# A change to a kernel

A Trainium2 kernel in raw Bass. Each change is traced through the code before it is run; then its result is given, and at the end why.

## The inputs

From the reference program:

~~~python
D_MODEL = 1024
BATCH = 1
SEQ = 256
DEPTH = 2
N_Q_HEADS = 8
N_KV_HEADS = 2
HEAD_DIM = 64
Q_GROUP = N_Q_HEADS // N_KV_HEADS
WINDOW = 128
BLOCK = 128
ROPE_THETA = 500000.0
ROT_DIM = HEAD_DIM // 4
ATTN_WIDTH = N_Q_HEADS * HEAD_DIM
KV_WIDTH = N_KV_HEADS * HEAD_DIM
NEG_INF = -1e30
CONV_WIDTH = D_MODEL // 2
CONV_K = 3
SSM_WIDTH = D_MODEL // 2
SSM_GROUP = 16
SSM_GROUPS = SSM_WIDTH // SSM_GROUP
SSM_STATE = 64
DT_MIN = 1e-3
DT_MAX = 1e-1
N_BRANCH = 3
GATE_WIDTH = N_BRANCH * D_MODEL
FFN_HIDDEN = -(-8 * D_MODEL // (3 * 256)) * 256
NORM_EPS = 1e-6
IN_SIZES = (ATTN_WIDTH, KV_WIDTH, KV_WIDTH, CONV_WIDTH, CONV_WIDTH, CONV_WIDTH, SSM_WIDTH, GATE_WIDTH)
IN_COLS = sum(IN_SIZES)
IN_SPLITS = tuple(int(v) for v in np.cumsum(IN_SIZES)[:-1])
EPS = 1e-6
CHUNK = 128
RET_HEADS = 4
RET_DK = 256
RET_DV = 512
RET_QK = RET_HEADS * RET_DK
RET_V = RET_HEADS * RET_DV
ROPE_BASE = 10000.0
SSD_INNER = 2 * D_MODEL
SSD_HEADDIM = 64
SSD_GROUPS = 4
SSD_STATE = 128
def setup_inputs(seed=0):
    out = dict(first_inputs(seed))
    for name, value in second_inputs(seed + 1).items():
        if name != "x":
            out[name + "_2"] = value
    return out
def setup_inputs(seed=0):
    import zlib
    import numpy as np
    out = dict(_drawn_inputs(seed))
    spreads = {}
    factors = {'b_gate': 5.222,
     'attn_sinks': 2.931,
     'ssm_a_re': 8.0,
     'ssm_b_re': 3.067,
     'ssm_b_im': 3.123,
     'ssm_c_re': 3.103,
     'ssm_c_im': 3.126,
     'conv_b_2': 2.879,
     'd_skip_2': 5.741,
     'ssd_norm_w_2': 3.835,
     'norm_ffn_w_2': 2.796,
     'final_norm_w_2': 2.89}
    for name, (base, spread) in spreads.items():
        noise = np.random.default_rng([zlib.crc32(name.encode()), seed]).standard_normal(out[name].shape)
        drawn = base * np.exp(spread * noise) if base else spread * noise
        out[name] = __import__('jax').numpy.asarray(drawn.astype(out[name].dtype))
    for name, factor in factors.items():
        out[name] = (out[name] * factor).astype(out[name].dtype)
    return out
~~~

## The kernel

This version passes the check below. Parts that the changes do not touch are left out, as marked.

~~~python
from contextlib import ExitStack
import concourse.bass as bass
from concourse import mybir
ALU = mybir.AluOpType
ACT = mybir.ActivationFunctionType
AX_X = mybir.AxisListType.X
F32 = mybir.dt.float32
F32R = mybir.dt.float32r
BF16 = mybir.dt.bfloat16
P = 128
T = 256
D = 1024
KD = D // P
DEPTH = 2
EPS = 1e-6
SLAB = 1024
RING = 4
# ... lines 18 to 23 stand in the diff
ROPE_BANKS = 2, 3, 0
N1 = 512 // P
STEP = 4
CH = T // STEP
PAIRS = 16
PC = 32
# ... lines 30 to 35 left out
WO_S, WO_T, FI_S2, FI_T2, FO_S2, FO_T2 = 136, 120, 144, 128, 188, 172
S2, T2 = 212, 180
TOTAL = DEPTH * (S1 + S2)
# ... lines 39 to 41 left out
SH, SP_, SG = 32, 64, 4
# ... lines 43 to 167 left out
def tasks2():
    after = {0: ("mean",), 1: ("roots",), 2: ("tok",), 3: ("h", 0), 4: ("h", 1), 5: ("h", 2), 6: ("h", 3), 7: ("lows",),
             8: ("plain",), 9: ("moved",), 10: ("dt",), 11: ("dt_copy",), 12: ("dt_rows",), 13: ("softplus",)}
# ... lines 171 to 199 left out
    after = {}
# ... lines 201 to 217 left out
    after.setdefault(Z_SLOTS[-1] + 1, []).append(("z_low", NI - 1))
# ... lines 219 to 221 left out
P_N = max(P1_N, P2_N)
P_FIRST = 2 * KD
C1_FIRST = C1["rope_c"][0]
# ... lines 225 to 247 stand in the diff
        root = place("root", [P, T])
        rinv = place("rinv", [P, T])
# ... lines 250 to 270 stand in the diff
        vrow = in_arena("vrow", 33792, [P, 2, P])
        prob = in_arena("prob", 34816, [P, HEADS, TRI])
# ... lines 273 to 275 left out
        cab = in_arena("cab", 71680, [P, 2, PAIRS, PC])
# ... lines 277 to 294 left out
        bt = in_arena("bt", 55296, [P, 2, PAIRS, P])
        bs = [in_arena("bs_re", 16384, [P, PAIRS, STEP, PC]), in_arena("bs_im", 91136, [P, PAIRS, STEP, PC])]
# ... lines 297 to 304 stand in the diff
        soft = place("soft", [P, 10, 2, HEADS], at=work_at + 4096)
        qt = in_arena("qt", 0, [P, 2 * RH, T])
# ... lines 307 to 349 left out
        def con1(name):
            return c1[:, C1[name][0]:C1[name][1]]
        def con2(name):
            return c2[:, C2[name][0]:C2[name][1]]
        acc = [ctx.enter_context(nc.psum_tensor(f"acc{i}", [P, 512], F32)) for i in range(4)]
        mid = [ctx.enter_context(nc.psum_tensor(f"mid{i}", [P, 512], F32)) for i in range(4)]
        def sem(name):
            return ctx.enter_context(nc.semaphore(name))
        landed = [sem(f"landed{i}") for i in range(RING)]
        hi_done = sem("hi_done")
        lo_v = sem("lo_v")
        used = sem("used")
# ... lines 362 to 365 left out
        x_in = [sem(f"x_in{j}") for j in range(2)]
        start_hi = sem("start_hi")
        start_lo = sem("start_lo")
        v_sum = sem("v_sum")
        sum_ok = sem("sum_ok")
# ... lines 371 to 381 left out
        consts2 = sem("consts2")
        decays = sem("decays")
# ... lines 384 to 389 stand in the diff
        log_ok = sem("log_ok")
        root_ok = sem("root_ok")
        hf_ok = sem("hf_ok")
# ... lines 393 to 491 left out
        def wait_used(eng, at, i):
            eng.wait_ge(used, at.slab + (i + 1 + RING))
        def wait_out(eng, at, t):
            eng.wait_ge(out[t % 4], at.four + (t // 4 + 3))
        class Final:
            split = 2 * DEPTH
            norm = 4 * DEPTH
        def ffn_layout(second):
            return (FI_S2, FI_T2, FO_S2, FO_T2) if second else (FI0, FI0, FO_S1, FO_T1)
        class Later:
            def __init__(self, at, it, slabs, tiles, ffn=0):
                self.n, self.norm, self.split, self.it = at.n, at.norm, at.split, it
# ... lines 504 to 507 left out
        def _(sp):
            def load(s, slot):
                sp.dma_start(w_raw[:, slot, :], weights[bass.ds(s, 1)].rearrange("a p n -> p (a n)")
# ... lines 511 to 517 stand in the diff
            sp.dma_start(c1[:, C1_FIRST:], c1_d[:, C1_FIRST:]).then_inc(tables_in, 16)
            sp.dma_start(p1[:, P_FIRST:], p_d[0, :, P_FIRST:]).then_inc(params, 16)
            with sp.Fori(1, TOTAL // RING + 1) as it:
                for slot in range(RING):
                    sp.wait_ge(lo_v, it * RING + (slot + 1 - RING))
# ... lines 523 to 542 stand in the diff
            def weights_of(at, i):
                pe.wait_ge(lo_v, at.slab + (i + 1))
            def bank(at, t):
                pe.wait_ge(out[t % 4], at.four + (t // 4 + 2))
            def products(at, i, dst, col, width, ks, hi, lo, first=True, last=True, need=None):
                slot = i % RING
                for j, k in enumerate(ks):
                    if need is not None:
                        need(k)
                    a = j * width + col
                    wh, wl = w_hi[:, slot, a:a + P], w_lo[:, slot, a:a + P]
                    mm(dst, wh, hi[:, k, :], start=first and j == 0, stop=False)
                    mm(dst, wh, lo[:, k, :], start=False, stop=False)
                    done = mm(dst, wl, hi[:, k, :], start=False, stop=last and j == len(ks) - 1)
                return done
            def slab_normed(at, i, t):
                weights_of(at, i)
                bank(at, t)
                slot, dst = i % RING, acc[t % 4][:, 0:T]
                for k in range(KD):
                    a = slice(k * P, k * P + P)
                    pe.wait_ge(hhi_ok, at.split * 4 + (k // 2 + 1))
                    mm(dst, w_hi[:, slot, a], h_hi[:, k, :], start=k == 0, stop=False)
                    mm(dst, w_lo[:, slot, a], h_hi[:, k, :], start=False, stop=False)
                for k in range(KD):
# ... lines 568 to 579 stand in the diff
                for k in range(KD):
                    pe.wait_ge(ready_lo, at.split * KD + (k + 1))
                    last = mm(dst, w_hi[:, slot, k * P:k * P + P], g_lo[:, k, :], start=False, stop=k == KD - 1)
                last.then_inc(used, 1)
            def slab_k8(at, i, t, need=None, hi=h_hi, lo=h_lo):
# ... lines 585 to 590 stand in the diff
                    if need is not None:
                        need(k)
                    for b in range(2):
                        dst = acc[t % 4][:, b * T:(b + 1) * T]
                        a = k * 2 * P + b * P
                        wh, wl = w_hi[:, slot, a:a + P], w_lo[:, slot, a:a + P]
# ... lines 597 to 600 left out
            def slab_k4(at, i, t, hi, lo, need=None):
                weights_of(at, i)
                bank(at, t)
                part_k4(at, i, t, range(4), hi, lo, need).then_inc(used, 1)
            def mixed_slabs(at, i):
                for ks in ((0, 1, 2, 3), (4, 5), (6, 7)):
                    for n in range(3):
# ... lines 608 to 610 left out
                        slot, dst = (i + n) % RING, acc[(i + n) % 4][:, 0:T]
                        for k in ks:
                            pe.wait_ge(v_mlo, at.n * 4 + (k // 2 + 1))
                            wh, wl = w_hi[:, slot, k * P:(k + 1) * P], w_lo[:, slot, k * P:(k + 1) * P]
                            mm(dst, wh, h_hi[:, k, :], start=k == 0, stop=False)
                            mm(dst, wh, h_lo[:, k, :], start=False, stop=False)
                            done = mm(dst, wl, h_hi[:, k, :], start=False, stop=k == KD - 1)
                        if ks[-1] == KD - 1:
                            done.then_inc(used, 1)
# ... lines 620 to 625 stand in the diff
            def slab_rows(at, i):
                c, j = divmod(i - V20, 4)
                weights_of(at, i)
                for r in range(2):
                    t = V20 + 8 * (c // 2) + 2 * (c % 2) + r
                    if j == 0:
                        bank(at, t)
                    dst = acc[t % 4][:, :]
# ... lines 634 to 644 left out
                done.then_inc(used, 1)
# ... lines 646 to 702 left out
            def s5_out(at):
# ... lines 704 to 707 left out
                for blk in range(N1):
                    for j in range(STEP):
                        for q in range(4):
                            pair = blk * 4 + q
# ... lines 712 to 718 left out
            def rope(at, b):
# ... lines 720 to 722 left out
                if b == 2:
                    pe.wait_ge(v_norm, at.norm * 3 + 1)
# ... lines 725 to 753 left out
            def values(at, h):
# ... lines 755 to 760 left out
                rows = slice(HD * g, HD * g + HD)
                mm(mid[0][rows, 0:T], vrow[:, 0, rows], probt[:, h % 2, 0:T], start=True, stop=False,
                   tile_position=(0, HD * g))
                mm(mid[0][rows, P:T], vrow[:, 1, rows], probt[:, h % 2, T:TRI], start=False, stop=True,
# ... lines 765 to 771 stand in the diff
                    slab_normed(at, i, i)
                elif i < CO0:
# ... lines 774 to 793 left out
            pe.sem_inc(used, RING)
# ... lines 795 to 936 left out
            def second_slab(at, i):
# ... lines 938 to 950 left out
                elif i < WO_S:
                    n, part = (i - SO_S - KD) // 2, (i - SO_S) % 2
                    if part == 0:
                        slabs_long(at, i, SO_T + KD + n, 2, NI, s_hi, s_lo,
                                   (lambda k: pe.wait_ge(v_slo, at.n * NI + (Z_ORDER.index(k) + 1))) if n == 0 else None)
# ... lines 956 to 958 left out
            def by_token(at):
                pe.wait_ge(v_norm, at.norm * 3 + 3)
# ... lines 961 to 963 left out
            for n in range(DEPTH):
                at = Layer(True, n)
                for task in tasks2():
# ... lines 967 to 992 left out
                    elif task[0] == "pair_y":
                        ssd_values(at, task[1])
# ... lines 995 to 1001 stand in the diff
            else:
                wait_out(eng, at, (FO_T2 if second else FO_T1) + b)
        def next_gain(at):
            return gain2 if at.split + 1 == DEPTH else (p1[:, 0:KD] if at.split + 1 < 2 * DEPTH else None)
        @block.scalar
        def _(act):
            def split(at, i):
                slot = i % RING
# ... lines 1010 to 1015 stand in the diff
            def square(at, second, which, b):
                wait_x(act, at, second, which, b)
                nc.scalar.activation(work[:, b, :], x[:, b, :], ACT.Square).then_inc(sq_ok, 1)
            def gained(at, second, b):
                gain = (par2 if second else par1)("g_ffn", b, b + 1)
                wait_x(act, at, second, 1, b)
                nc.scalar.activation(g_hi[:, b, :], x[:, b, :], ACT.Identity, scale=gain).then_inc(gain_hi, 1)
            def ln_exp():
                nc.scalar.preload_act_table_set("natural_log_exp_and_others")
            def roots_of(at, which):
                act.wait_ge(mean_ok, at.norm + (which + 1))
                nc.scalar.activation(root[:, :], mid[0][:, 0:T], ACT.Ln, bias=EPS).then_inc(log_ok, 1)
                act.wait_ge(log_ok, at.norm + (which + 1))
                nc.scalar.activation(rinv[:, :], root[:, :], ACT.Exp, scale=-0.5).then_inc(root_ok, 1)
            def middle_roots(at):
                act.wait_ge(v_m2, 2)
                nc.scalar.activation(root[:, :], m2[:, :], ACT.Ln).then_inc(log_ok, 1)
                act.wait_ge(log_ok, at.norm + 1)
                nc.scalar.activation(rinv[:, :], root[:, :], ACT.Exp, scale=-0.5).then_inc(root_ok, 1)
            def plain_roots():
# ... lines 1036 to 1038 left out
                nc.scalar.activation(r1[:, :], root[:, :], ACT.Exp, scale=-0.5).then_inc(rootb_ok, 1)
            def cast_h(at, j):
                act.wait_ge(hf_ok, at.split * 4 + (j + 1))
                nc.scalar.copy(h_hi[:, 2 * j:2 * j + 2, :], work[:, 2 * j:2 * j + 2, :]).then_inc(hhi_ok, 1)
            def raw(gain, b):
                nc.scalar.activation(g_hi[:, b, :], x[:, b, :], ACT.Identity, scale=gain[:, b:b + 1]).then_inc(start_hi, 1)
            def residual(at, second, b):
                gain = next_gain(at)
                wait_x(act, at, second, 2, b)
# ... lines 1048 to 1053 stand in the diff
                si, ti, so, to = ffn_layout(second)
                square(at, second, 1, KD - 1)
                gained(at, second, KD - 1)
                split(at, si + AHEAD)
                ln_exp()
# ... lines 1059 to 1061 left out
                def pair(now, first):
                    for b in range(2):
# ... lines 1064 to 1066 left out
                        nc.scalar.activation(f_act[:, b, :], f_act[:, b, :], ACT.Silu).then_inc(out[(ti + 2 * b) % 4], 1)
# ... lines 1068 to 1070 left out
                if at.split + 1 < 2 * DEPTH:
                    act.dma_start(p1[:, :], p_d[at.split + 1, :, :]).then_inc(params, 16)
# ... lines 1073 to 1078 left out
                elif at.split + 1 < 2 * DEPTH:
                    act.wait_ge(params, 16 * (at.split + 2))
                for b in range(KD):
                    for j in range(3):
                        if b or j:
                            split(at, so + 3 * b + j + AHEAD)
                        if at.split == 0 and (b, j) == (1, 0):
# ... lines 1086 to 1093 stand in the diff
                nc.scalar.activation(tiny[:, 2, :], tiny[:, 1, :], ACT.Exp).then_inc(a_prep, 1)
                act.wait_ge(v_prep, at.n * 3 + 2)
                nc.scalar.activation(tiny[:, 26, :], tiny[:, 5, :], ACT.Sin).then_inc(a_prep, 1)
                nc.scalar.activation(tiny[:, 27, :], tiny[:, 6, :], ACT.Sin, bias=HALF_PI).then_inc(a_prep, 1)
            def power_zero(at):
                for part, name in enumerate(("b_re", "b_im")):
                    nc.scalar.copy(bs[part][:, :, STEP - 1, :],
# ... lines 1101 to 1108 left out
            def turned_copy(at, g):
                part, first = g // 4, 4 * (g % 4)
                act.wait_ge(pe_tr, at.n * 8 + (g + 1))
                nc.scalar.copy(bt[:, part, first:first + 4, :].rearrange("p a s -> p (a s)"), mid[g % 4][:, :]).then_inc(a_bt, 1)
# ... lines 1113 to 1127 left out
            def gelu(at):
                nc.scalar.preload_act_table(ACT.Gelu_apprx_tanh)
                for blk in range(N1):
# ... lines 1131 to 1134 left out
                    nc.scalar.copy(ys_hi[:, blk, :], ysg[:, blk, :]).then_inc(a_yshi, 1)
                nc.scalar.preload_act_table(ACT.Sigmoid)
            def probs(at, h):
# ... lines 1138 to 1140 left out
                nc.scalar.copy(probt[:, h % 2, :], mid[1 + h % 2][:, 0:TRI]).then_inc(a_pt, 1)
            def attended(at, a):
                act.wait_ge(pe_pv, at.n * 8 + (2 * a + 2))
                nc.scalar.copy(o_hi[:, a, :], mid[0][:, 0:T]).then_inc(a_ohi, 1)
            def first_slab(at, i):
                split(at, i + AHEAD)
                bank = acc[i % 4]
# ... lines 1148 to 1155 left out
                elif i < G0:
# ... lines 1157 to 1161 left out
                    if part == 2:
                        wait_out(act, at, i)
                        nc.scalar.copy(cv_hi[:, b, :], cy[:, b % 2, :]).then_inc(a_chi, 1)
                elif i < CO0:
                    evac(at, i, i, gate[:, i - G0, :], bank[:, 0:T], ACT.Sigmoid, bias=par1("b_gate", i - G0, i - G0 + 1))
                elif GL0 <= i < AO0:
# ... lines 1168 to 1170 left out
                    nc.scalar.copy(yv_hi[:, a:a + 2, :], yv[:, a:a + 2, :]).then_inc(a_yvhi, 1)
# ... lines 1172 to 1174 left out
                elif SO0 <= i < MX0:
                    act.wait_ge(v_mg, at.n * 4 + (i - SO0 + 1))
                    a = 2 * (i - SO0)
                    nc.scalar.copy(h_hi[:, a:a + 2, :], work[:, a:a + 2, :]).then_inc(a_mhi, 1)
            act.dma_start(p1[:, 0:P_FIRST], p_d[0, :, 0:P_FIRST]).then_inc(gains_in, 16)
            act.dma_start(c1[:, 0:C1_FIRST], c1_d[:, 0:C1_FIRST]).then_inc(consts, 16)
            ln_exp()
            start = Layer(False, 0)
            act.wait_ge(gains_in, 16)
            for j in range(2):
# ... lines 1185 to 1191 stand in the diff
                    split(start, 2)
            for n in range(DEPTH):
                at = Layer(False, n)
                for task in tasks1(n):
# ... lines 1196 to 1212 left out
                    elif task[0] == "vt_copy":
                        act.wait_ge(pe_v, n + 1)
                        nc.scalar.copy(vrow[:, :, :], mid[1][:, 0:T]).then_inc(a_v, 1)
# ... lines 1216 to 1224 left out
            def values(at, c):
# ... lines 1226 to 1228 left out
                for r in range(2):
                    b = 2 * (c % 2) + r
                    nc.scalar.activation(vr[:, r, c * VCOLS:(c + 1) * VCOLS], acc[b][:, :], ACT.Identity,
                                         scale=rtok[:, r:r + 1]).then_inc(out[b], 2)
# ... lines 1233 to 1236 left out
            def ret_out(at, h):
                act.wait_ge(pe_ry, at.n * 4 + (h + 1))
                for e in range(2):
                    nc.scalar.copy(yr[:, 4 * h + 2 * e:4 * h + 2 * e + 2, :], mid[e][:, :]).then_inc(a_yr, 1)
# ... lines 1241 to 1265 left out
            def pair(at, b):
# ... lines 1267 to 1326 left out
            for n in range(DEPTH):
                at = Layer(True, n)
                act.dma_start(rdec[:, :, :], decay_d).then_inc(decays, 16)
                for task in tasks2():
                    if task[0] == "slab":
                        second_slab(at, task[1])
                    elif task[0] == "roots":
# ... lines 1334 to 1337 left out
                        nc.scalar.copy(wdt_hi[:, :, :], par2("w_dt").rearrange("p (k h) -> p k h", k=KD)).then_inc(a_dt, 1)
# ... lines 1339 to 1343 left out
                    elif task[0] == "tok":
                        act.wait_ge(pe_tok, n + 1)
                        nc.scalar.copy(rtok[:, :], mid[2][:, 0:2]).then_inc(a_tok, 1)
# ... lines 1347 to 1371 left out
        def _(dve):
            tt, ts, stt = nc.vector.tensor_tensor, nc.vector.tensor_scalar, nc.vector.scalar_tensor_tensor
            copy = nc.vector.tensor_copy
            ADD, SUB, MUL, MAX, MIN = ALU.add, ALU.subtract, ALU.mult, ALU.max, ALU.min
# ... lines 1376 to 1381 left out
                    return self.n
            def split(at, i):
# ... lines 1384 to 1389 stand in the diff
                dve.wait_ge(gain_hi, at.split * KD + (b + 1))
                stt(g_lo[:, b, :], x[:, b, :], gain, g_hi[:, b, :].bitcast(F32), MUL, SUB).then_inc(gain_lo, 1)
            def root_of(at, which):
                step = (at.norm + which) * 3
                dve.wait_ge(root_ok, at.norm + (which + 1))
                stt(rtmp[:, :], mid[0][:, 0:T], EPS, rinv[:, :], ADD, MUL).then_inc(v_norm, 1)
                dve.wait_ge(v_norm, step + 1)
                stt(rtmp[:, :], rtmp[:, :], -0.5, rinv[:, :], MUL, MUL).then_inc(v_norm, 1)
                dve.wait_ge(v_norm, step + 2)
                stt(rinv[:, :], rtmp[:, :], 1.5, rinv[:, :], ADD, MUL).then_inc(v_norm, 1)
            def wait_root(at, which):
                dve.wait_ge(v_norm, (at.norm + which) * 3 + 3)
            def scaled_x(at, gain, dst, j):
                stt(dst[:, 2 * j, :], x[:, 2 * j, :], gain[:, 2 * j:2 * j + 1], rinv[:, :], MUL, MUL)
                stt(dst[:, 2 * j + 1, :], x[:, 2 * j + 1, :], gain[:, 2 * j + 1:2 * j + 2], rinv[:, :], MUL, MUL).then_inc(hf_ok, 1)
            def low_h(at, j):
                dve.wait_ge(hhi_ok, at.split * 4 + (j + 1))
                a = slice(2 * j, 2 * j + 2)
                tt(h_lo[:, a, :], work[:, a, :], h_hi[:, a, :].bitcast(F32), SUB).then_inc(h_ok, 1)
            def raw(split_n, gain, b):
                dve.wait_ge(start_hi, split_n * KD + (b + 1))
                stt(g_lo[:, b, :], x[:, b, :], gain[:, b:b + 1], g_hi[:, b, :].bitcast(F32), MUL, SUB).then_inc(start_lo, 1)
            def pair_sum(index, j):
                dve.wait_ge(sq_ok, index * KD + (2 * j + 2))
                if j:
                    if j > 1:
                        dve.wait_ge(v_sum, index * 3 + (j - 1))
                    tt(work[:, 0:2, :], work[:, 0:2, :], work[:, 2 * j:2 * j + 2, :], ADD).then_inc(v_sum, 1)
# ... lines 1418 to 1423 stand in the diff
                    if j > 1:
                        dve.wait_ge(v_sumb, j - 1)
# ... lines 1426 to 1434 left out
            def middle_root(at):
                step = at.norm * 3
                dve.wait_ge(root_ok, at.norm + 1)
                tt(rtmp[:, :], m2[:, :], rinv[:, :], MUL).then_inc(v_norm, 1)
                dve.wait_ge(v_norm, step + 1)
                stt(rtmp[:, :], rtmp[:, :], -0.5, rinv[:, :], MUL, MUL).then_inc(v_norm, 1)
                dve.wait_ge(v_norm, step + 2)
                stt(rinv[:, :], rtmp[:, :], 1.5, rinv[:, :], ADD, MUL).then_inc(v_norm, 1)
# ... lines 1443 to 1449 left out
                dve.wait_ge(v_normb, 3)
            def residual(at, b):
# ... lines 1452 to 1458 stand in the diff
            def ffn(at, second, own=None):
                si, ti, so, to = ffn_layout(second)
                gained(at, second, KD - 1)
                pair_sum(at.norm + 1, 3)
# ... lines 1463 to 1465 left out
                def pair(now, first):
                    for b in range(2):
# ... lines 1468 to 1472 left out
                        tt(f_act[:, b, :], acc[(t - 1) % 4][:, 0:T], rinv[:, :], MUL).then_inc(v_gate, 1)
# ... lines 1474 to 1477 left out
                        tt(f_prod[:, b, :], f_act[:, b, :], acc[t % 4][:, 0:T], MUL).then_inc(out[t % 4], 1)
                        wait_out(dve, now, t)
                        tt(f_prod[:, b, :], f_prod[:, b, :], rinv[:, :], MUL).then_inc(v_prod, 1)
# ... lines 1481 to 1483 left out
                        copy(f_hi[:, k, :], f_prod[:, b:b + 1, :]).then_inc(ff_hi, 1)
                        dve.wait_ge(ff_hi, now.ffn + (b + 1))
                        tt(f_lo[:, k, :], f_prod[:, b:b + 1, :], f_hi[:, k, :].bitcast(F32), SUB).then_inc(ff_lo, 1)
# ... lines 1487 to 1491 left out
                if at.split + 1 == DEPTH:
                    tt(gain2[:, :], p1[:, 0:KD], con1("g_mid"), MUL).then_inc(v_gain2, 1)
                    dve.wait_ge(v_gain2, 1)
                ahead = Layer(False, 1)
                for n in range(KD):
                    for m in range(3):
# ... lines 1498 to 1500 left out
                            prep(ahead, own)
                        elif at.split == 0 and (n, m) == (2, 0):
                            prep_c(ahead, own)
                        elif at.split == 0 and n >= 3 and m < 2 and 2 * (n - 3) + m < 6:
                            double(ahead, own, 2 * (n - 3) + m)
                    wait_used(dve, at, so + 3 * n + 2)
                    tt(x[:, n, :], x[:, n, :], acc[(to + n) % 4][:, 0:T], ADD).then_inc(out[(to + n) % 4], 1)
                    if n:
                        residual(at, n - 1)
                residual(at, KD - 1)
            def prep(at, own):
                a_re, a_im = par1("a_re"), par1("a_im")
                dve.wait_ge(a_prep, at.n * 4 + 1)
# ... lines 1514 to 1659 left out
            def rot(at, own, j):
# ... lines 1661 to 1672 left out
                flat = [zs[:, part, :, :].rearrange("p a c -> p (a c)") for part in range(2)]
# ... lines 1674 to 1676 left out
            def scan(at, own):
                dve.wait_ge(dve_step, own.turned_back)
                flat = decay[:, :, :].rearrange("p a c -> p (a c)")
# ... lines 1680 to 1699 left out
            def ssm_y(at):
                for blk in range(N1):
                    if blk % 2 == 0:
                        dve.wait_ge(pe_y, at.n * N1 + (blk + 2))
                    flat = u[:, blk, :, :].rearrange("p j k -> p (j k)")
# ... lines 1705 to 1740 left out
            def first_slab(at, own, i):
                split(at, i + AHEAD)
                bank = acc[i % 4]
# ... lines 1744 to 1747 left out
                elif C0 <= i < G0:
                    b, part = (i - C0) // 3, (i - C0) % 3
                    if part == 1:
# ... lines 1751 to 1760 left out
                        stt(y, zpad[:, 7:7 + T], w[1], y, MUL, ADD).then_inc(dve_step, 1)
                        dve.wait_ge(dve_step, own.next())
                        stt(y, zpad[:, 6:6 + T], w[0], y, MUL, ADD).then_inc(dve_step, 1)
                        dve.wait_ge(dve_step, own.next())
                    elif part == 2:
                        wait_used(dve, at, i)
                        tt(cy[:, b % 2, :], ccx[:, b % 2, :], bank[:, 0:T], MUL).then_inc(out[i % 4], 1)
                elif i == G0:
                    conv_lo(at, N1 - 1)
                elif CO0 <= i < GL0:
# ... lines 1771 to 1775 left out
                    tt(work[:, 2 * n:2 * n + 2, :], gate[:, 8 + 2 * n:10 + 2 * n, :],
                       bank[:, :].rearrange("p (b t) -> p b t", b=2), MUL).then_inc(out[i % 4], 1)
                elif AO0 <= i < MX0:
                    n, g = (i - AO0, 0) if i < SO0 else (i - SO0, 16)
                    mine = slice(2 * n, 2 * n + 2)
# ... lines 1781 to 1785 left out
                    if g == 0:
                        wait_out(dve, at, CO0 + n)
                        tt(work[:, mine, :], work[:, mine, :], add, ADD).then_inc(dve_step, 1)
                        dve.wait_ge(dve_step, own.next())
                    else:
                        tt(work[:, mine, :], work[:, mine, :], add, ADD).then_inc(v_mg, 1)
                        dve.wait_ge(a_mhi, at.n * 4 + (n + 1))
                        tt(h_lo[:, mine, :], work[:, mine, :], h_hi[:, mine, :].bitcast(F32), SUB).then_inc(v_mlo, 1)
                elif GL0 <= i < AO0:
                    n = i - GL0
                    mine = slice(2 * n, 2 * n + 2)
                    wait_out(dve, at, i)
                    tt(yv[:, mine, :], ysg[:, mine, :], glu[:, n, :].rearrange("p (b t) -> p b t", b=2), MUL).then_inc(v_yv, 1)
                    dve.wait_ge(a_yvhi, at.n * 2 + (n + 1))
                    tt(yv_lo[:, mine, :], yv[:, mine, :], yv_hi[:, mine, :].bitcast(F32), SUB).then_inc(v_yvlo, 1)
                elif MX0 <= i:
                    wait_used(dve, at, i)
                    tt(x[:, i - MX0, :], x[:, i - MX0, :], bank[:, 0:T], ADD).then_inc(out[i % 4], 1)
                    if i > MX0:
                        gained(at, False, i - MX0 - 1)
                        if (i - MX0) % 2 == 0:
                            pair_sum(at.norm + 1, (i - MX0) // 2 - 1)
            dve.wait_ge(gains_in, 16)
            start = Layer(False, 0)
            for j in range(2):
# ... lines 1811 to 1817 stand in the diff
                    split(start, 2)
            dve.wait_ge(consts, 16)
            dve.wait_ge(pad_ok, 1)
            own = Steps()
            for n in range(DEPTH):
# ... lines 1823 to 1889 left out
            def conv(at, own, i):
                b = i - X20
                bank, y = acc[i % 4], cv[:, b % 2, :]
# ... lines 1893 to 1975 left out
            def pair(at, b):
# ... lines 1977 to 2007 left out
            def second_slab(at, own, i):
                split(at, i + AHEAD)
                bank = acc[i % 4]
# ... lines 2011 to 2059 left out
            for n in range(DEPTH):
                at = Layer(True, n)
                for task in tasks2():
# ... lines 2063 to 2078 left out
                    elif task[0] == "lows":
# ... lines 2080 to 2082 left out
                        tt(wdt_lo[:, :, :], par2("w_dt").rearrange("p (k h) -> p k h", k=KD), wdt_hi[:, :, :].bitcast(F32),
                           SUB).then_inc(v_dt, 1)
# ... lines 2085 to 2119 left out
                        z_norm(at, task[1])
                    elif task[0] == "z_low":
                        z_low(at, task[1])
# ... lines 2123 to 2130 stand in the diff
           ssd_out_2, w_o_2, norm_ffn_w_2, w_gate_up_2, w_down_2, final_norm_w_2):
    import numpy as np
    import concourse.bacc as bacc
    from concourse.bass_utils import run_bass_kernel_spmd
    arr = np.asarray
    f32 = np.float32
    def blocks(w, width=P):
        k, n = w.shape
# ... lines 2139 to 2150 left out
    def long_slabs(w):
        b = blocks(w)
        n, _, k, _ = b.shape
# ... lines 2154 to 2159 left out
    stream = np.zeros((TOTAL + RING, P, SLAB), f32)
    p_d = np.zeros((2 * DEPTH, P, P_N), f32)
    at = 0
    def push(part):
        nonlocal at
        part = part.reshape(-1, P, SLAB)
# ... lines 2166 to 2169 left out
        return np.concatenate(parts, axis=1)
# ... lines 2171 to 2219 left out
        for part in (xbc, g, z):
# ... lines 2221 to 2268 left out
    c2_d = np.zeros((P, C2_N), f32)
    inv = (f32(10000.0) ** (-np.arange(P, dtype=f32) / f32(P))).astype(f32)
    ang = (pos[:, None] * inv).astype(f32)
    tri = np.concatenate([i <= j, np.ones((P, P), bool), i <= j], axis=1)
    c2_d[:, C2["cos"][0]:C2["cos"][1]] = np.cos(ang).T
    c2_d[:, C2["sin"][0]:C2["sin"][1]] = np.sin(ang).T
    c2_d[:, C2["tri"][0]:C2["tri"][1]] = tri
    gap = np.concatenate([j - i, j + P - i, j - i], axis=1)
# ... lines 2277 to 2287 stand in the diff
~~~

## The check

Each version is built for the chip and then run in the instruction-level simulator with its race detector on. The run must end, and the outputs must be finite and agree with the reference within bounds. A version can fail by a data race, a semaphore race, a deadlock, NaN or inf, wrong values, a read of memory that it has not written, or a refusal by the build. The simulator fills memory that was never written with NaN and refuses most reads of bytes that still belong to an earlier tile. The race detector takes semaphore waits and drains, with what follows from them, as order. Queue order serves between TensorE's matmuls and transposes, except in the row-tile case below; on another engine it does not order a compute instruction's write after an earlier compute instruction's read, whatever the distance. It also counts as data races, when nothing orders them, two engines on one PSUM bank and 32-partition quadrant, reads included; two matmuls from different row tiles of one tiling mode into one bank and quadrant; and two Pool instructions in which different Q7 cores both read or both write the same 16 partitions, the cores being counted from each operand's start partition. A wait on an engine's compute instruction covers its earlier compute instructions. Most reads of SBUF or PSUM bytes last written under another tensor's name are refused, padding included.

## Change 1, to the kernel above

~~~diff
--- before.py
+++ after.py
@@ -18,6 +18,7 @@
 AHEAD = 3
 FF = 22
 VCOLS = 512
+WARM = 11
 HEADS, KV_HEADS, HD = 8, 2, 64
 ROT = 16
 SCORE_BANKS = 0, 1, 2
@@ -225,23 +226,27 @@
 def hybrid_kernel(nc, weights, x_t, p_d, c1_d, c2_d, decay_d, out_t):
     with ExitStack() as ctx:
         top = [16512]
-        def place(name, shape, dtype=F32, at=None):
+        def place(name, shape, dtype=F32, at=None, lead=0):
             n = 4
             for v in shape[1:]:
                 n *= v
+            n += 4 * lead
             if at is None:
                 at = top[0]
                 top[0] += -(-n // 32) * 32
             assert at + n <= nc.sbuf_usable_end, (name, at + n)
+            if lead:
+                flat = nc.alloc_sbuf_tensor_at(name, [shape[0], n // 4], dtype, offset=at)
+                return flat[:, lead:].rearrange("p (a b) -> p a b", a=shape[1])
             return nc.alloc_sbuf_tensor_at(name, shape, dtype, offset=at)
         w_raw = place("w_raw", [P, RING, SLAB])
-        w_hi = place("w_hi", [P, RING, SLAB], F32R)
-        w_lo = place("w_lo", [P, RING, SLAB], F32R)
-        sel = place("sel", [P, SH], F32R)
         gain2 = place("gain2", [P, KD])
+        w_hi = place("w_hi", [P, RING, SLAB], F32R, lead=4)
+        rtok = place("rtok", [P, 2])
+        w_lo = place("w_lo", [P, RING, SLAB], F32R, lead=4)
         x = place("x", [P, KD, T])
-        h_hi = place("h_hi", [P, KD, T], F32R)
-        h_lo = place("h_lo", [P, KD, T], F32R)
+        h_hi = place("h_hi", [P, KD, T], F32R, lead=4)
+        h_lo = place("h_lo", [P, KD, T], F32R, lead=4)
         work_at = top[0]
         work = place("work", [P, KD, T])
         norm_at = top[0]
@@ -250,21 +255,22 @@
         rtmp = place("rtmp", [P, T])
         zpad_at = top[0]
         zpad = place("zpad", [P, 8 + T])
+        sel = place("sel", [P, SH], F32R)
         c1_at = top[0]
         c1 = place("c1", [P, C1_N])
         p_at = top[0]
         p1 = place("p1", [P, P_N])
         fac = place("fac", [P, 2 * STEP, PAIRS])
-        rtok = place("rtok", [P, 2])
         arena = top[0]
-        def in_arena(name, at, shape, dtype=F32):
-            return place(name, shape, dtype, arena + at)
-        f_hi = in_arena("f_hi", 0, [P, FF, T], F32R)
-        f_lo = in_arena("f_lo", 22528, [P, FF, T], F32R)
-        f_act = in_arena("f_act", 45056, [P, 2, T])
-        f_prod = in_arena("f_prod", 47104, [P, 2, T])
-        g_hi = in_arena("g_hi", 51200, [P, KD, T], F32R)
-        g_lo = in_arena("g_lo", 59392, [P, KD, T], F32R)
+        def in_arena(name, at, shape, dtype=F32, lead=0):
+            return place(name, shape, dtype, arena + at, lead)
+        f_hi = in_arena("f_hi", 0, [P, FF, T], F32R, lead=4)
+        f_lo = in_arena("f_lo", 22592, [P, FF, T], F32R, lead=4)
+        f_act = in_arena("f_act", 46144, [P, 2, T])
+        f_prod = in_arena("f_prod", 48192, [P, 2, T])
+        g_hi = in_arena("g_hi", 52288, [P, KD, T], F32R, lead=4)
+        g_lo = in_arena("g_lo", 60608, [P, KD, T], F32R, lead=4)
+        xg = in_arena("xg", 52288, [P, KD, T])
         gate = in_arena("gate", 0, [P, 24, T])
         u = in_arena("u", 24576, [P, N1, STEP, CH])
         qk = in_arena("qk", 28672, [P, 5, T])
@@ -297,8 +303,8 @@
         lag = in_arena("lag", 91136, [P, PAIRS, STEP, PC])
         ce = [in_arena("ce_re", 47104, [P, PAIRS, STEP, PC]), in_arena("ce_im", 75776, [P, PAIRS, STEP, PC])]
         u4 = place("u4", [P, N1, 4, CH], at=work_at)
-        ptmp = in_arena("ptmp", 45056, [P, 2, PAIRS * PC])
-        tiny = in_arena("tiny", 49152, [P, 32, PAIRS])
+        ptmp = in_arena("ptmp", 46144, [P, 2, PAIRS * PC])
+        tiny = in_arena("tiny", 50240, [P, 32, PAIRS])
         sqm = in_arena("sqm", 88064, [P, KD, T])
         r1 = in_arena("r1", 96256, [P, T])
         m2 = in_arena("m2", 97280, [P, T])
@@ -384,6 +390,9 @@
         params = sem("params")
         v_above = sem("v_above")
         pad_ok = sem("pad_ok")
+        a_half = sem("a_half")
+        v_half = sem("v_half")
+        xg_ok = sem("xg_ok")
         stored = sem("stored")
         sq_ok = sem("sq_ok")
         mean_ok = sem("mean_ok")
@@ -511,7 +520,7 @@
                              ).then_inc(landed[slot], 16)
             for j in range(2):
                 mine = slice(j * KD // 2, (j + 1) * KD // 2)
-                sp.dma_start(x[:, mine, :], x_t.rearrange("(k p) t -> p k t", p=P)[:, mine, :]).then_inc(x_in[j], 16)
+                sp.dma_start(x[:, mine, :], x_t[:, mine, :]).then_inc(x_in[j], 16)
                 load(j, j)
             for slot in range(2, RING):
                 load(slot, slot)
@@ -523,20 +532,31 @@
                     load(it * RING + slot, slot)
             for j in range(4):
                 sp.wait_ge(hf_ok, 4 * Final.split + j + 1)
-                sp.dma_start(out_t.rearrange("(k p) t -> p k t", p=P)[:, 2 * j:2 * j + 2, :],
+                sp.dma_start(out_t[:, 2 * j:2 * j + 2, :],
                              work[:, 2 * j:2 * j + 2, :]).then_inc(stored, 16)
             sp.wait_ge(stored, 64)
             for slot in range(RING):
                 sp.wait_ge(landed[slot], 16 * (TOTAL // RING + 1))
         @block.gpsimd
         def _(pool):
-            nc.gpsimd.memset(zpad[:, 0:8], 0.0).then_inc(pad_ok, 1)
+            nc.gpsimd.memset(zpad[:, :], 0.0).then_inc(pad_ok, 1)
         @block.tensor
         def _(pe):
             mm = nc.tensor.matmul
             def mean(at, which):
                 pe.wait_ge(sum_ok, at.norm + which + 1)
                 mm(mid[0][:, 0:T], con1("ones_d"), work[:, 2, :], start=True, stop=True).then_inc(mean_ok, 1)
+            def last_mean(part):
+                if part == 0:
+                    pe.wait_ge(sum_ok, Final.norm + 1)
+                    mm(mid[0][:, 0:T], con1("ones_d"), work[:, 2, :], start=True, stop=False)
+                else:
+                    pe.wait_ge(sq_ok, Final.norm * KD + KD)
+                    mm(mid[0][:, 0:T], con1("ones_d"), work[:, KD - 1, :], start=False, stop=True).then_inc(mean_ok, 1)
+            def warm():
+                pe.wait_ge(pad_ok, 1)
+                for _ in range(WARM):
+                    mm(mid[3][:, 0:T], zpad[:, 0:P], zpad[:, 0:T], start=True, stop=True)
             def gained_mean():
                 pe.wait_ge(sumb_ok, 1)
                 mm(mid[1][:, 0:T], con1("ones_d"), sqm[:, 2, :], start=True, stop=True).then_inc(meanb_ok, 1)
@@ -568,12 +588,17 @@
                     pe.wait_ge(h_ok, at.split * 4 + (k // 2 + 1))
                     last = mm(dst, w_hi[:, slot, k * P:k * P + P], h_lo[:, k, :], start=False, stop=k == KD - 1)
                 last.then_inc(used, 1)
-            def slab_raw(at, i, t, ready_hi, ready_lo):
-                weights_of(at, i)
+            def slab_raw(at, i, t, ready_hi, ready_lo, halved=False):
+                if not halved:
+                    weights_of(at, i)
                 bank(at, t)
                 slot, dst = i % RING, acc[t % 4][:, 0:T]
                 for k in range(KD):
                     a = slice(k * P, k * P + P)
+                    if halved and k == 0:
+                        pe.wait_ge(v_half, i + 1)
+                    elif halved and k == KD // 2:
+                        weights_of(at, i)
                     pe.wait_ge(ready_hi, at.split * KD + (k + 1))
                     mm(dst, w_hi[:, slot, a], g_hi[:, k, :], start=k == 0, stop=False)
                     mm(dst, w_lo[:, slot, a], g_hi[:, k, :], start=False, stop=False)
@@ -585,6 +610,14 @@
                 weights_of(at, i)
                 bank(at, t)
                 products(at, i, acc[t % 4][:, 0:T], 0, P, range(KD), hi, lo, need=need).then_inc(used, 1)
+            def slab_halved(at, i, t):
+                def half_ready(k):
+                    if k == 0:
+                        pe.wait_ge(v_half, i + 1)
+                    elif k == KD // 2:
+                        weights_of(at, i)
+                bank(at, t)
+                products(at, i, acc[t % 4][:, 0:T], 0, P, range(KD), g_hi, g_lo, need=half_ready).then_inc(used, 1)
             def part_k4(at, i, t, ks, hi, lo, need=None):
                 slot = i % RING
                 for k in ks:
@@ -620,6 +653,8 @@
             def slabs_long(at, i, t, n, blocks, hi, lo, need=None):
                 bank(at, t)
                 for m in range(n):
+                    if at.split + 1 == 2 * DEPTH and t == FO_T2 + KD - 1 and m == n - 1:
+                        last_mean(0)
                     weights_of(at, i + m)
                     ks = range(m * KD, min(m * KD + KD, blocks))
                     products(at, i + m, acc[t % 4][:, 0:T], 0, P, ks, hi, lo, m == 0, m == n - 1, need).then_inc(used, 1)
@@ -765,7 +800,9 @@
                    tile_position=(0, HD * g)).then_inc(pe_pv, 1)
             def first_slab(at, i):
                 if i == 0:
-                    slab_raw(at, i, i, start_hi, start_lo)
+                    slab_raw(at, i, i, start_hi, start_lo, at.n == 0)
+                elif i == 1 and at.n == 0:
+                    slab_halved(at, i, i)
                 elif i < K0:
                     slab_k8(at, i, i, None, g_hi, g_lo)
                 elif i == K0:
@@ -995,7 +1032,7 @@
                     elif task[0] == "z_m":
                         ssd_mean(at, task[1])
                 ffn(at, True)
-            mean(Final, 0)
+            last_mean(1)
         def wait_x(eng, at, second, which, b):
             if which == 1:
                 wait_out(eng, at, (WO_T if second else MX0) + b)
@@ -1010,6 +1047,10 @@
                 act.wait_ge(landed[slot], (at.slab // RING + (i // RING + 1)) * 16)
                 act.wait_ge(used, at.slab + (i + 1))
                 nc.scalar.copy(w_hi[:, slot, :], w_raw[:, slot, :]).then_inc(hi_done, 1)
+            def split_halves(i):
+                act.wait_ge(landed[i], 16)
+                nc.scalar.copy(w_hi[:, i, 0:SLAB // 2], w_raw[:, i, 0:SLAB // 2]).then_inc(a_half, 1)
+                nc.scalar.copy(w_hi[:, i, SLAB // 2:], w_raw[:, i, SLAB // 2:]).then_inc(hi_done, 1)
             def evac(at, i, t, dst, src, func=ACT.Copy, **kw):
                 wait_used(act, at, i)
                 nc.scalar.activation(dst, src, func, **kw).then_inc(out[t % 4], 1)
@@ -1048,6 +1089,8 @@
                 if gain is not None:
                     raw(gain, b)
                 square(at, second, 2, b)
+                if at.split + 1 == 2 * DEPTH:
+                    nc.scalar.activation(xg[:, b, :], x[:, b, :], ACT.Identity, scale=con1("g_final")[:, b:b + 1]).then_inc(xg_ok, 1)
                 if at.split + 1 == DEPTH:
                     nc.scalar.activation(sqm[:, b, :], x[:, b, :], ACT.Square, scale=con1("g_mid")[:, b:b + 1]).then_inc(sqm_ok, 1)
             def ffn(at, second):
@@ -1086,8 +1129,11 @@
                             prep(Layer(False, 1))
                     if b:
                         residual(at, second, b - 1)
+                if at.split + 1 == 2 * DEPTH:
+                    ln_exp()
                 residual(at, second, KD - 1)
-                ln_exp()
+                if at.split + 1 < 2 * DEPTH:
+                    ln_exp()
             def prep(at):
                 nc.scalar.activation(tiny[:, 0, :], par1("log_dt"), ACT.Exp).then_inc(a_prep, 1)
                 act.wait_ge(v_prep, at.n * 3 + 1)
@@ -1185,7 +1231,7 @@
                 act.wait_ge(x_in[j], 16)
                 for b in range(j * KD // 2, (j + 1) * KD // 2):
                     raw(p1[:, 0:KD], b)
-                split(start, j)
+                split_halves(j)
             for b in range(KD):
                 nc.scalar.activation(work[:, b, :], x[:, b, :], ACT.Square).then_inc(sq_ok, 1)
                 if b == 3:
@@ -1384,6 +1430,12 @@
                 slot = i % RING
                 dve.wait_ge(hi_done, at.slab + (i + 1))
                 tt(w_lo[:, slot, :], w_raw[:, slot, :], w_hi[:, slot, :].bitcast(F32), SUB).then_inc(lo_v, 1)
+            def split_halves(i):
+                one, two = slice(0, SLAB // 2), slice(SLAB // 2, SLAB)
+                dve.wait_ge(a_half, i + 1)
+                tt(w_lo[:, i, one], w_raw[:, i, one], w_hi[:, i, one].bitcast(F32), SUB).then_inc(v_half, 1)
+                dve.wait_ge(hi_done, i + 1)
+                tt(w_lo[:, i, two], w_raw[:, i, two], w_hi[:, i, two].bitcast(F32), SUB).then_inc(lo_v, 1)
             def gained(at, second, b):
                 gain = (par2 if second else par1)("g_ffn", b, b + 1)
                 wait_x(dve, at, second, 1, b)
@@ -1418,6 +1470,13 @@
                 if j == 3:
                     dve.wait_ge(v_sum, index * 3 + 3)
                     tt(work[:, 2, :], work[:, 0, :], work[:, 1, :], ADD).then_inc(sum_ok, 1)
+            def last_sum():
+                index = Final.norm
+                dve.wait_ge(sq_ok, index * KD + (KD - 1))
+                dve.wait_ge(v_sum, index * 3 + 2)
+                tt(work[:, 0, :], work[:, 0, :], work[:, KD - 2, :], ADD).then_inc(v_sum, 1)
+                dve.wait_ge(v_sum, index * 3 + 3)
+                tt(work[:, 2, :], work[:, 0, :], work[:, 1, :], ADD).then_inc(sum_ok, 1)
             def gained_sum(j):
                 dve.wait_ge(sqm_ok, 2 * j + 2)
                 if j:
@@ -1452,7 +1511,9 @@
                 gain = next_gain(at)
                 if gain is not None:
                     raw(at.split + 1, gain, b)
-                if b % 2:
+                if at.split + 1 == 2 * DEPTH and b == KD - 2:
+                    last_sum()
+                elif b % 2 and not (at.split + 1 == 2 * DEPTH and b == KD - 1):
                     pair_sum(at.norm + 2, b // 2)
                     if at.split + 1 == DEPTH:
                         gained_sum(b // 2)
@@ -1811,7 +1872,7 @@
                 dve.wait_ge(x_in[j], 16)
                 for b in range(j * KD // 2, (j + 1) * KD // 2):
                     raw(0, p1[:, 0:KD], b)
-                split(start, j)
+                split_halves(j)
             for j in range(4):
                 pair_sum(0, j)
                 if j == 1:
@@ -2123,8 +2184,10 @@
                 ffn(at, True)
             root_of(Final, 0)
             wait_root(Final, 0)
+            dve.wait_ge(xg_ok, KD)
             for j in range(4):
-                scaled_x(Final, con1("g_final"), work, j)
+                pair = slice(2 * j, 2 * j + 2)
+                tt(work[:, pair, :], xg[:, pair, :], rinv[:, :].unsqueeze(1).to_broadcast([P, 2, T]), MUL).then_inc(hf_ok, 1)
 def kernel(x, norm_mix, w_in, b_gate, attn_sinks, w_attn_o, conv_w, w_conv_o, ssm_a_re, ssm_a_im, ssm_b_re, ssm_b_im,
            ssm_c_re, ssm_c_im, ssm_d, ssm_log_dt, w_ssm_glu, w_ssm_o, w_mix_o, norm_ffn, w_ffn_in, w_ffn_out,
            norm_final, norm_mix_w_2, w_in_2, ret_out_2, conv_w_2, conv_b_2, dt_bias_2, a_log_2, d_skip_2, ssd_norm_w_2,
@@ -2277,11 +2340,12 @@
     log_g = np.log(1.0 - 2.0 ** (-5.0 - np.arange(RH)))
     decay_d = np.where(tri[:, None, :], np.exp(log_g[None, :, None] * np.maximum(gap, 0)[:, None, :]), 0.0)
     decay_d = np.ascontiguousarray((decay_d * 256.0 ** -0.5).astype(f32))
-    ins = {"weights_d": stream, "x_d": np.ascontiguousarray(arr(x)[0].T), "p_d": p_d,
+    ins = {"weights_d": stream, "x_d": np.ascontiguousarray(arr(x)[0].T.reshape(KD, P, T).transpose(1, 0, 2)), "p_d": p_d,
            "c1_d": c1_d, "c2_d": c2_d, "decay_d": decay_d}
     nc = bacc.Bacc("TRN2", target_bir_lowering=False, num_devices=1)
     args = [nc.dram_tensor(name, a.shape, mybir.dt.from_np(a.dtype), kind="ExternalInput").ap() for name, a in ins.items()]
-    args.append(nc.dram_tensor("out_d", (D, T), F32, kind="ExternalOutput").ap())
+    args.append(nc.dram_tensor("out_d", (P, KD, T), F32, kind="ExternalOutput").ap())
     hybrid_kernel(nc, *args)
     result = run_bass_kernel_spmd(nc, [ins], core_ids=[0])
-    return np.ascontiguousarray(result.results[0]["out_d"].T)[None]
+    out = result.results[0]["out_d"].transpose(1, 0, 2).reshape(D, T)
+    return np.ascontiguousarray(out.T)[None]
~~~

### Trace

1. The hunks, in order.
 - `WARM = 11`: a constant.
 - `place` gains `lead`: `w_hi`, `w_lo`, `h_hi`, `h_lo`, `f_hi`, `f_lo`, `g_hi`, `g_lo` start 16 bytes into their allocations. `gain2`, `rtok`, `sel` move. `f_lo`, `f_act`, `f_prod`, `g_hi`, `g_lo`, `ptmp`, `tiny` get new arena offsets; `xg` is new at 52288.
 - Semaphores `a_half`, `v_half`, `xg_ok`.
 - `x_t` and `out_t` become `[P, KD, T]` in DRAM.
 - The Pool memset covers all of `zpad`.
 - PE: `last_mean`, `warm`, halved waits for slabs 0 and 1, `last_mean(0)` inside `slabs_long`, `last_mean(1)` for `mean(Final, 0)`.
 - ACT: `split_halves`, `xg` copies, `ln_exp` earlier in the last FFN.
 - DVE: `split_halves`, `last_sum`, a new branch in `residual`, final multiply from `xg`.
 - Host: layouts of x and of the output.

2. Arena extents in bytes. `f_hi` is 22·1024+16 = 22544, below 22592. `f_lo` ends at 45136, below 46144. `f_act` ends at 48192, `f_prod` at 50240. `ptmp` is 46144 to 50240 and `tiny` 50240 to 52288, where `g_hi` begins. `g_hi` ends at 60496, below 60608; `g_lo` ends at 68816. Does the longer `g_lo` meet a new neighbour? Among the printed ones, `bt` spans 55296 to 71680 and already overlapped `g_lo`, and `cab` starts at 71680. No new printed overlap. Whether anything else stands at `zpad_at`, where `sel` now follows, is left out. Growth outside the arena is small.

3. Lead view. `w_hi`: n = 16384+16, the flat tensor has 4100 columns, `flat[:, 4:]` has 4096 and splits as 4 by 1024. The start is a multiple of 4 bytes, which the Trainium skill's SBUF page asks of fp32 operands. Closed.

4. Layouts. `arr(x)[0].T` is (1024, 256); reshaped to (8, 128, 256) and transposed it is (128, 8, 256), so element [p, k, t] is row k·128+p, as the old rearrange gave. The output inverts this with `transpose(1, 0, 2).reshape(D, T)`. Closed.

5. Pool memset of `zpad[:, :]`. Could it land over later data in columns 8 onward? `dve.wait_ge(pad_ok, 1)` precedes DVE's layer loop, and slabs after the first three need `lo_v` increments that DVE gives after that wait. A convolution writer is therefore behind it. `warm` would read `zpad`, but no changed line calls it, so it adds no instruction.

6. Halved split, slab 0. ACT: `landed[0] >= 16`, first half, `a_half` = 1, second half, `hi_done` = 1. DVE: `a_half >= 1`, low of the first half, `v_half` = 1; `hi_done >= 1`, second half, `lo_v` = 1. PE: at k=0 it waits `v_half >= 1`, reads columns 0 to 511 for k = 0..3, and at k=4 `weights_of` waits `lo_v >= 1`. Slab 1: the same with 2. In `slab_raw` the later low-part loop follows both waits. The dropped `used` wait guarded a slot nobody had yet used. The SP reload waits for `lo_v`, which covers the earlier DVE half. Closed.

7. `xg` over `g_hi`. ACT writes `xg[:, b, :]` after `wait_x(act, at, second, 2, b)`, i.e. after DVE consumed FFN-output tile b. FFN-input products, the last readers of `g_hi` and `g_lo`, are before that on PE, and DVE's reads of `g_hi` come earlier too. DVE reads `xg` after `xg_ok >= KD` = 8, from eight increments, in its own name. Closed.

8. Last sum, values. The index is `Final.norm` = 8. b=1 adds nothing; b=3 gives `v_sum` 25; b=5 gives 26. At b=6 `last_sum` waits `sq_ok >= 71` and `v_sum >= 26`, adds `work[6]` (27), and writes `work[2]` with `sum_ok` = 9. PE adds `ones_d` times `work[7]` with `start=False`. The arithmetic covers all eight squares. What remains is when DVE reaches b=6 and when PE asks for it.

9. PE side. `if at.split + 1 == 2 * DEPTH and t == FO_T2 + KD - 1 and m == n - 1: last_mean(0)`. In the last layer `at.split` is 3, so the test holds in tile 172+7 = 179, before its last slab. The output stage has 24 slabs, 188 to 211, three per tile (`so + 3 * n + 2` on DVE); FF=22 blocks fill three slabs of at most eight. So before slab 211 PE executes `pe.wait_ge(sum_ok, Final.norm + 1)`, that is 9. The slab's products and `.then_inc(used, 1)` come after it. The PE call itself is left out, but DVE's indexing and the totals S2 = 212 and T2 = 180 fix its shape.

10. DVE side, the last trip n=7: the splits, then `wait_used(dve, at, so + 3 * n + 2)` with index 188+23 = 211, then the add into `x[:, 7, :]`, then `if n: residual(at, n - 1)`, which is `residual(at, 6)`. Does `wait_used` really demand slab 211? It asks `used >= at.slab + 211 + 1 + RING`. PE starts `used` at RING by `pe.sem_inc(used, RING)` and adds one per slab, so this value is reached only when slab 211 is finished.

11. Can `sum_ok` reach 9 in another way? `pair_sum` raises it once per index at j=3. Index 0 is the start, and each of the four layers has `at.norm + 1` and `at.norm + 2`. Index 8 is the ninth, and in the last layer `residual` routes it to `last_sum` at b=6; b=7 is excluded from `pair_sum`. Eight increments exist before it. No other printed line raises `sum_ok`.

12. The cycle: PE waits before slab 211 for `sum_ok` 9. DVE gives that only in `residual(at, 6)`, behind a wait for `used` after slab 211. PE is in program order here, so slab 211 cannot issue past the wait. Could the omitted lines in DVE's m loop hold a residual? They precede `prep(ahead, own)` in an if/elif chain, and the printed call `residual(at, n - 1)` is after the wait regardless; a second call would double counts. The cycle stands.

13. Remaining places. ACT's `residual(at, second, 6)` waits only for tile 178, so `sq_ok` 71 arrives and ACT is not the blocker. It then stalls at tile 179's `wait_x`. The open accumulation in `mid[0]` would be legal next to `acc[3]`, another bank. The final multiply broadcasts `rinv` and writes `work` after `root_ok`, hence after the mean. These are never reached.

14. Weighing. The halved splits, moved buffers, `xg` and host layouts close on the printed lines. The wait in `last_mean(0)` stands one slab too early for a sum DVE forms only after that slab, on every schedule. The forecast is a hang near the end of the last FFN: PE on `sum_ok`, DVE on `used`, ACT on the output tile, SP on `hf_ok`. The residual doubt is the omitted PE call of `slabs_long` and the omitted aliases around `sel`.

Verdict before the run: it deadlocks (chance of passing: 4 in 100).

### Result

The version deadlocked.

~~~text
DeadlockException: Deadlock detected!
simulate(): machine quiescent with 41 timeline(s) still parked — deadlock:
  core 0 I-16353: parked on SemWait { wait: SyncWait { sync_type: semaphore, id: 119, ant_name: Some("sum_ok"), wait_mode: sem_ge_imm, wait_value: Some(9), wait_reg: None }, receive_overhead_ns: 29 }
  core 0 I-16370:
~~~

## Trying a fix

Step 12 found it: `I-16353`, parked on `sum_ok` for 9, matches PE's wait in `last_mean(0)` before slab 211; the entry for `I-16370` is cut. A repair can run `residual(at, 6)` ahead of DVE's `wait_used` on slab 211, which keeps the early partial mean.

~~~diff
--- before.py
+++ after.py
@@ -1565,7 +1565,10 @@
                         elif at.split == 0 and n >= 3 and m < 2 and 2 * (n - 3) + m < 6:
                             double(ahead, own, 2 * (n - 3) + m)
+                    early = at.split + 1 == 2 * DEPTH and n == KD - 1
+                    if early:
+                        residual(at, n - 1)
                     wait_used(dve, at, so + 3 * n + 2)
                     tt(x[:, n, :], x[:, n, :], acc[(to + n) % 4][:, 0:T], ADD).then_inc(out[(to + n) % 4], 1)
-                    if n:
+                    if n and not early:
                         residual(at, n - 1)
                 residual(at, KD - 1)
~~~

DVE now needs only `sq_ok` 71 before `sum_ok` 9. ACT gives that after tile 178 and its trailing splits, the last of which, 214, needs `used` only through slab 210. PE can therefore run slab 211 and DVE add tile 179. No count changes. The risk is a fault that the hang hid in the final `xg` multiply, or a left-out alias around the moved `sel`; both seem unlikely. Chance of passing: 86 in 100.

The patched version passed the check.

The run confirms that the cycle is gone, and that in the simulator the values agree and no race is reported; the patched version was not run on a chip. It cures the fault and keeps the early seven-block mean. DVE's add of tile 179 now follows `residual(at, 6)`. The forecast's "needs only `sq_ok` 71" is short: `last_sum` also waits for `v_sum` 26 and 27, both from DVE itself. `warm` still has no printed call.

## Why change 1 failed

A queue blocked on a semaphore does not reach its later increments until the wait is met, so a wait moved ahead of a slab holds back that slab's `used`. The rule follows from the code's program order on each engine. A chip would hang too: the Trainium skill's hang page lists unsatisfiable semaphore waits, and its TensorE page keeps matmuls in program order. Before the change `mean(Final, 0)` came after all slabs.

The trace in hindsight. The forecast was right. Steps 9 to 12 decided it, and they hold. Step 9 rested on the left-out PE call of `slabs_long`, and step 12 on left-out lines in DVE's m loop; the reported wait for 9 and the passing repair settle both doubts. The doubt in steps 2 and 14 about aliases near `sel` is settled for the simulator only, by the patched version, which keeps that layout. Step 2's "No new printed overlap" is true of `g_lo` but not of the whole arena: `f_act` ended at 47104, where `ce_re` starts, and now ends at 48192, inside it. The patched version passed with that overlap. The runs showed no second fault.

To carry over. When a wait is moved earlier in an engine's program, find the instruction that gives its increment and check that no wait before that instruction needs, directly or through other engines, an increment that the moved wait now holds back.
